# A change to a kernel

A Trainium2 kernel in raw Bass for eight cores. Each change is traced through the code before it is run; then its result is given, and at the end why.

## The inputs

From the reference program:

~~~python
D_MODEL = 2048
BATCH = 2
SEQ = 4096
DEPTH = 1
HEAD_DIM = 128
ATTN_WIDTH = D_MODEL // 2
CONV_WIDTH = D_MODEL - ATTN_WIDTH
N_Q_HEADS = ATTN_WIDTH // HEAD_DIM
N_KV_HEADS = max(1, N_Q_HEADS // 4)
KV_WIDTH = N_KV_HEADS * HEAD_DIM
WINDOW = 128
BLOCK = 128
CONV_K = 3
D_FF = ((8 * D_MODEL // 3 + 255) // 256) * 256
EPS = 1e-6
NEG_INF = -1e30
SPLIT_SIZES = (ATTN_WIDTH, KV_WIDTH, KV_WIDTH, CONV_WIDTH, CONV_WIDTH, CONV_WIDTH)
IN_WIDTH = sum(SPLIT_SIZES)
def setup_inputs(seed: int = 0) -> dict:
    key = jax.random.key(seed)
    ks = jax.random.split(key, 17)
    f32 = jnp.float32
    nrm = lambda k, shape, sc: jax.random.normal(k, shape, f32) * sc
    gain = lambda k, shape: 1.0 + 0.02 * jax.random.normal(k, shape, f32)
    return {
        "x": jax.random.normal(ks[0], (BATCH, SEQ, D_MODEL), f32),
        "attn_norm_w": gain(ks[1], (DEPTH, D_MODEL)),
        "w_in": nrm(ks[2], (DEPTH, D_MODEL, IN_WIDTH), D_MODEL ** -0.5),
        "sink_logits": nrm(ks[3], (DEPTH, N_Q_HEADS), 0.5),
        "mix_conv_w": nrm(ks[4], (DEPTH, CONV_K, CONV_WIDTH), CONV_K ** -0.5),
        "mix_conv_b": nrm(ks[5], (DEPTH, CONV_WIDTH), 0.02),
        "attn_out_norm_w": gain(ks[6], (DEPTH, ATTN_WIDTH)),
        "conv_out_norm_w": gain(ks[7], (DEPTH, CONV_WIDTH)),
        "w_out": nrm(ks[8], (DEPTH, D_MODEL, D_MODEL), D_MODEL ** -0.5),
        "ffn_norm_w": gain(ks[9], (DEPTH, D_MODEL)),
        "w_gate": nrm(ks[10], (DEPTH, D_MODEL, D_FF), D_MODEL ** -0.5),
        "w_up": nrm(ks[11], (DEPTH, D_MODEL, D_FF), D_MODEL ** -0.5),
        "ffn_conv_w": nrm(ks[12], (DEPTH, CONV_K, D_FF), CONV_K ** -0.5),
        "ffn_conv_b": nrm(ks[13], (DEPTH, D_FF), 0.02),
        "w_down": nrm(ks[14], (DEPTH, D_FF, D_MODEL), D_FF ** -0.5),
        "final_norm_w": gain(ks[15], (D_MODEL,)),
    }
~~~

## The kernel

This version passes the check below. Parts that the changes do not touch are left out, as marked.

~~~python
import numpy as np
import concourse.bass as bass
import concourse.mybir as mybir
from concourse.bass_utils import run_bass_kernel_spmd
F32 = mybir.dt.float32
BF16 = mybir.dt.bfloat16
AF = mybir.ActivationFunctionType
ALU = mybir.AluOpType
D = 2048
S = 4096
NB = 2
TOK = 1024
HALO = 129
EXT = TOK + 2 * HALO
NQ = TOK + 2
DFF = 5632
NCH = DFF // 128
GRP = 11
NGRP = NCH // GRP
INW = 4608
EPS = 1e-6
MASK = 1.0e30
NPAR = 282
SMALL = 0
A0 = 2688
XRES = A0
H2T = XRES + 65664
MIXT = H2T + 32832
REST = MIXT + 32832
ARENA = REST + 78476
H1T = A0
QT = H1T + 41024
KT = QT + 16416
VTOK = KT + 5632
SQ = VTOK + 5632
RSTDBC = SQ + 16416
SBUF = RSTDBC + 5120
assert SBUF + 3080 <= RSTDBC + 8208
R1BC = RSTDBC + 8208
assert R1BC + 5136 <= MIXT
KRAW = SQ
VRAW = KRAW + 10256
assert VRAW + 11264 <= R1BC
NXB = 12
WBUF = REST
R2 = REST + 32768
UBUF = R2
CUBUF = UBUF + 4116
YCV = CUBUF + 4116
R1SQ = YCV + 4104
PBUF = R2 + 16452
PN = PBUF + 3080
PT = PN + 2304
BIAS2 = PT + 1536
Q9 = BIAS2 + 1032
BIAST = Q9 + 32
KMASK = BIAST + 6144
SQC = KMASK + 520
assert SQC + 12312 <= ARENA
ACC1 = R2
SQX = ACC1 + 5632
LN1 = SQX
assert SQX + 3 * 2568 <= PBUF
ACT0 = MIXT
WDB = ACT0 + 45056
GBUF = WDB + 22528
ABUF = GBUF + 4108
R2BC = ABUF + 4104
SEG = 342
GUB = REST + 49152
assert R2BC + 4104 <= GUB
SM_IDENT = 0
SM_ONES = 256
SM_PAR = 512
SM_ST = 1640
SM_HF = 2144
SM_EPS = 2152
SM_ONESF = 2160
SEGX = [(0, 640), (640, 642)]
KP = [0, 320, 640, 961]
KN = [320, 320, 321, 321]
VT = [[0, 1, 2, 3, 4], [5, 6, 7, 8, 9, 10]]
W_BLOCKS = [128 * hh for hh in range(8)]
for _g in range(8):
    W_BLOCKS += [3584 + 128 * _g, 2560 + 128 * _g, 1536 + 128 * _g]
NSEG = 3 * len(W_BLOCKS)
NATT = 66
NL = 258
AO = 8
P_AW, P_CW, P_MW0, P_MW1, P_MW2, P_MB, P_SINK, P_FW0 = 0, 8, 16, 24, 32, 40, 48, 56
P_FW1, P_FW2, P_FB = P_FW0 + 44, P_FW0 + 88, P_FW0 + 132
ST_MIN, ST_DEN, ST_RCP, ST_NSINK, ST_R1 = 0, 3, 6, 9, 19
P_W2, P_WF, P_W1, P_SINK2 = P_FB + 44, P_FB + 60, P_FB + 76, P_FB + 92
OUT_BANK = (4, 0)
GATE_BANK = 4
DOWN_BANKS = (2, 3, 7)
PARTS = [(0, 512), (512, 256), (768, 128), (896, 128)]
def _ranges(c0, n):
    out = []
    off = 0
    while n > 0:
        m = min(512, n)
        out.append((c0, m, off))
        c0 += m
        off += m
        n -= m
    return out
def seg_cols(b, k):
    if b < 8 or (b - 8) % 3 == 2:
        return 128 + SEG * k, SEG
    return 127 + (SEG + 1) * k, SEG + 1
def adds_to(p):
    return (p + 1) - 1 - (1 if p >= 16 else 0)
def att(n):
    g, r = n // 33, n % 33
    if r == 32:
        return 4 * g, 9, 8, NL
    return 4 * g + r // 8, r % 8 + 1, 128, 384
def sinks_to(n):
    return sum(1 for q in range(n + 1) if att(q)[1] in (1, 2, 9))
EDGE = {1: (0, 129, 0), 2: (0, 1, 128), 8: (257, 127, 130), 9: (129, 129, 130)}
def edges_to(n):
    return sum(1 for q in range(n + 1) if att(q)[1] in EDGE)
def part_units(p):
    t0, nt = PARTS[p]
    r = 512 // nt
    return [(j * r, r) for j in range(16 // r)]
def slot_count(i):
    return i // 8 + (1 if i % 8 >= 4 else 0)
def gslot(c, k):
    return (2 * c + k + 3) % 6
class Mem:
    def __init__(self, arena, ps):
        self.arena = arena
        self.ps = ps
        cv = self.view
        self.ident = cv(SM_IDENT, [128], BF16)
        self.ones = cv(SM_ONES, [128], BF16)
        self.par = cv(SM_PAR, [NPAR], F32)
        self.st = cv(SM_ST, [126], F32)
        self.hf = cv(SM_HF, [2], F32)
        self.onesf = cv(SM_ONESF, [128], F32)
        self.epsT = cv(SM_EPS, [1], F32)
        self.h1T = cv(H1T, [16, EXT], BF16)
        self.h1flat = cv(H1T, [16 * EXT], BF16)
        self.qT = cv(QT, [8, NQ], BF16)
        self.kT = cv(KT, [2, 1408], BF16)
        self.vtok = cv(VTOK, [11, 256], BF16)
        self.vraw = cv(VRAW, [11, 256], F32)
        self.diag = cv(KRAW, [10, 128], F32)
        self.diag2 = cv(KRAW + 5120, [2], F32)
        self.sq = cv(SQ, [8, NQ], BF16)
        self.rstdbc = cv(RSTDBC, [2, NQ], F32)
        self.r1bc = cv(R1BC, [1284], F32)
        self.kraw = cv(KRAW, [2, EXT], F32)
        self.xb = [cv(MIXT + 2568 * i, [642], F32) for i in range(NXB)]
        self.mixT = cv(MIXT, [16, NQ], BF16)
        self.wob = cv(WBUF, [8, 16, 128], BF16)
        self.wkv = cv(WBUF, [16, 512], BF16)
        self.u_sb = cv(UBUF, [1029], F32)
        self.cu = cv(CUBUF, [1029], F32)
        self.ycv = cv(YCV, [1026], F32)
        self.r1sq = cv(R1SQ, [1029], F32)
        self.bias2 = cv(BIAS2, [2, NL], BF16)
        self.q9 = cv(Q9, [2, 8], BF16)
        self.pf = [cv(PBUF, [385], F32), cv(PBUF + 1540, [385], F32)]
        self.sb = [cv(SBUF, [385], F32), cv(SBUF + 1540, [385], F32)]
        self.pn = [cv(PN + 768 * i, [384], BF16) for i in range(3)]
        self.pt = [cv(PT, [3, 128], BF16), cv(PT + 768, [3, 128], BF16)]
        self.biasT = cv(BIAST, [8, 384], BF16)
        self.kmask = cv(KMASK, [260], BF16)
        self.sqc = cv(SQC, [6, NQ], BF16)
        self.acc1 = cv(ACC1, [1408], F32)
        self.sqx = [cv(SQX + 2568 * i, [642], F32) for i in range(3)]
        self.ln1 = cv(LN1, [1284], F32)
        self.xres = cv(XRES, [16, NQ], F32)
        self.h2T = cv(H2T, [16, NQ], BF16)
        self.sqt = cv(GBUF, [NQ], F32)
        self.acc = cv(ABUF, [NQ], F32)
        self.r2bc = cv(R2BC, [NQ], F32)
        self.actb = [cv(ACT0, [GRP, 1024], BF16), cv(ACT0 + 22528, [GRP, 1024], BF16)]
        self.gub = cv(GUB, [6, 16, 128], BF16)
        self.wdb = [cv(WDB, [GRP, 512], BF16), cv(WDB + 11264, [GRP, 512], BF16), cv(ACT0, [GRP, 512], BF16),
                    cv(ACT0 + 11264, [GRP, 512], BF16)]
        self.gbuf = cv(GBUF, [NQ + 1], F32)
        self.abuf = cv(ABUF, [1024], F32)
        self.sq3 = [cv(GBUF, [512], F32), cv(GBUF + 2048, [512], F32)]
        self.acc3 = [cv(ABUF, [512], F32), cv(ABUF + 2048, [512], F32)]
        self.r3bc = [cv(R2BC, [512], F32), cv(R2BC + 2048, [512], F32)]
        self.yt = [None, cv(H2T, [16, 256], F32), cv(H2T + 16384, [16, 128], F32), cv(H2T + 24576, [16, 128], F32)]
    def view(self, off, shape, dtype):
        n = int(np.prod(shape))
        sz = 2 if dtype == BF16 else 4
        assert off % 4 == 0
        w = (n * sz + 3) // 4
        assert off + 4 * w <= ARENA, (off, shape)
        ap = self.arena[:, off // 4: off // 4 + w]
        if dtype == BF16:
            ap = ap.bitcast(BF16)[:, 0:n]
        if len(shape) == 2:
            ap = ap.rearrange("p (a b) -> p a b", a=shape[0], b=shape[1])
        elif len(shape) == 3:
            ap = ap.rearrange("p (a b c) -> p a b c", a=shape[0], b=shape[1], c=shape[2])
        return ap
    def psb(self, bank):
        return self.ps[:, bank * 512:(bank + 1) * 512].bitcast(BF16).rearrange("p (a b) -> p a b", a=8, b=128)
    def thirds(self, bank, lo, n):
        return self.ps[:, bank * 512:(bank + 3) * 512].rearrange("p (a b) -> p a b", a=3, b=512)[:, :, lo:lo + n]
    def sq_conv(self, g):
        return self.sqc[:, g, :] if g < 6 else self.sq[:, g - 6, :]
    def xpart(self, p, dc, r):
        t0, nt = PARTS[p]
        return self.xres[:, dc:dc + r, 1 + t0:1 + t0 + nt]
class Sems:
    def __init__(self, nc):
# ... lines 216 to 253 left out
        self.rcp = s("rcp")
        self.pn = s("pn")
        self.t_mm = s("t_mm")
        self.ptc = s("ptc")
        self.pv_mm = s("pv_mm")
        self.ave = s("ave")
# ... lines 260 to 286 left out
def build_program():
    nc = bass.Bass("TRN2", target_bir_lowering=False)
    dt = {}
    dt["xA"] = nc.dram_tensor("xA", [16, 128, 640], F32, kind="ExternalInput").ap()
    dt["xB"] = nc.dram_tensor("xB", [16, 128, 642], F32, kind="ExternalInput").ap()
    dt["w_kv"] = nc.dram_tensor("w_kv", [8, 128, 1024], F32, kind="ExternalInput").ap()
    dt["w_in"] = nc.dram_tensor("w_in", [36, 128, 2048], F32, kind="ExternalInput").ap()
    dt["w_out"] = nc.dram_tensor("w_out", [16, 128, 2048], F32, kind="ExternalInput").ap()
    dt["w_gate"] = nc.dram_tensor("w_gate", [NCH, 128, 2048], F32, kind="ExternalInput").ap()
    dt["w_up"] = nc.dram_tensor("w_up", [NCH, 128, 2048], F32, kind="ExternalInput").ap()
    dt["w_down"] = nc.dram_tensor("w_down", [16, 128, GRP * 512], F32, kind="ExternalInput").ap()
    dt["xT"] = nc.dram_tensor("xT", [16, 128, NQ], F32, kind="ExternalInput").ap()
    dt["params"] = nc.dram_tensor("params", [128, NPAR], F32, kind="ExternalInput").ap()
    dt["kmask"] = nc.dram_tensor("kmask", [128, 260], F32, kind="ExternalInput").ap()
    dt["hflag"] = nc.dram_tensor("hflag", [128, 2], F32, kind="ExternalInput").ap()
    dt["biast"] = nc.dram_tensor("biast", [128, 8 * 384], F32, kind="ExternalInput").ap()
    dt["bias2"] = nc.dram_tensor("bias2", [8, 2 * NL], F32, kind="ExternalInput").ap()
    dt["ident"] = nc.dram_tensor("ident", [128, 128], F32, kind="ExternalInput").ap()
    dt["y"] = nc.dram_tensor("y", [128, 16 * TOK], F32, kind="ExternalOutput").ap()
    m = Mem(nc.alloc_sbuf_tensor("arena", [128, ARENA // 4], F32), nc.alloc_psum_tensor("ps", [128, 4096], F32))
# ... lines 307 to 342 left out
    e.wait_ge(s.d_out, 16 * 4 * len(PARTS))
def pool_program(e, dt, m, s):
    def load_win(i):
        sl = i % 8
        if i < 6:
            e.wait_ge(s.sq1, 30 if i == 4 else 32)
        elif i < 12:
            e.wait_ge(s.v_mm, 2)
        else:
            e.wait_ge(s.seg_mm, 3 * (i - 11))
        e.dma_start(out=m.wob[:, sl].rearrange("p a b -> p (a b)"), in_=dt["w_in"][W_BLOCKS[i - 4] // 128]).then_inc(s.d_wb[sl], 16)
    def load_wo(dc):
        sl = (36 + dc) % 8
        if dc < 8:
            e.wait_ge(s.seg_mm, 3 * (25 + dc))
        else:
            e.wait_ge(s.o_mm, dc - 7)
        e.dma_start(out=m.wob[:, sl].rearrange("p a b -> p (a b)"), in_=dt["w_out"][dc]).then_inc(s.d_wb[sl], 16)
    def load_gu(h):
        c, k = h // 2, h % 2
        src = dt["w_gate"] if k == 0 else dt["w_up"]
        if h >= 6:
            e.wait_ge(s.g_mm if k == 0 else s.up_mm, c - 2)
        sl = gslot(c, k)
        e.dma_start(out=m.gub[:, sl].rearrange("p a b -> p (a b)"), in_=src[c]).then_inc(s.d_gu[sl], 16)
    def load_wd(k):
        b = k % 2 if k < 14 else k - 12
        if k >= 14:
            e.wait_ge(s.dn_mm, 8 * 12)
        elif k >= 2:
            e.wait_ge(s.dn_mm, 8 * (k - 1))
        e.dma_start(out=m.wdb[b].rearrange("p a b -> p (a b)"), in_=dt["w_down"][k]).then_inc(s.d_wd[b], 16)
    for q in range(8):
        if q >= 2:
            e.wait_ge(s.sq1, 2 * q - 3)
        e.dma_start(out=m.wkv[:, 2 * q:2 * q + 2, :].rearrange("p a b -> p (a b)"), in_=dt["w_kv"][q]).then_inc(s.d_wk[q], 16)
    e.dma_start(out=m.ident, in_=dt["ident"][:, :]).then_inc(s.d_id, 16)
    e.dma_start(out=m.kmask, in_=dt["kmask"][:, :]).then_inc(s.d_km, 16)
    def probabilities(n):
        hq, i, nq, nk = att(n)
        e.wait_ge(s.rcp, n + 1)
        if n >= 3:
            e.wait_ge(s.t_mm, n - 2)
        e.tensor_scalar_mul(out=m.pn[n % 3][0:nq, 0:nk], in0=m.pf[n % 2][0:nq, 0:nk],
                            scalar1=m.st[0:nq, ST_RCP + n % 3:ST_RCP + n % 3 + 1]).then_inc(s.pn, 1)
    for i in range(4, 12):
        load_win(i)
        if i == 6:
            e.dma_start(out=m.biasT.rearrange("p a b -> p (a b)"), in_=dt["biast"][:, :]).then_inc(s.d_bt, 16)
            e.dma_start(out=m.bias2[0:8].rearrange("p a b -> p (a b)"), in_=dt["bias2"][:, :]).then_inc(s.d_b2, 16)
    for x in range(3, NSEG + 1):
        if x % 3 == 0:
            i = 11 + x // 3
            if i < 36:
                load_win(i)
            else:
                load_wo(i - 36)
        if 0 <= x - AO - 1 < NATT:
            probabilities(x - AO - 1)
    for dc in range(8, 16):
        load_wo(dc)
    for h in range(6):
        load_gu(h)
    e.wait_ge(s.o_mm, 16)
    load_wd(0)
    load_wd(1)
    def after_chunk(c):
        for h in range(2 * (c + 3), min(2 * (c + 4), 2 * NCH)):
            load_gu(h)
    for c in range(GRP):
        after_chunk(c)
    for gi in range(1, NGRP):
        after_chunk(gi * GRP)
        for k in range(4 * gi - 2, 4 * gi + 1):
            load_wd(k)
        for cl in range(1, GRP):
            after_chunk(gi * GRP + cl)
            if cl == 1:
                load_wd(4 * gi + 1)
            if gi == NGRP - 1 and cl in (2, 3):
                load_wd(4 * gi + cl)
    for p in range(len(PARTS)):
        u0 = sum(len(part_units(q)) for q in range(p))
        for j in range(1, len(part_units(p)) - (1 if p == 3 else 0)):
            u = u0 + j
            e.wait_ge(s.sq3s, u + 1)
            if u - p - 1 > 0:
                e.wait_ge(s.acc3s, u - p - 1)
            e.tensor_tensor(out=m.acc3[p % 2], in0=m.acc3[p % 2], in1=m.sq3[u % 2], op=ALU.add).then_inc(s.acc3s, 1)
    e.wait_ge(s.xw, 4)
    e.wait_ge(s.r3, 9)
    nt = PARTS[3][1]
    e.tensor_tensor(out=m.yt[3][:, 12:16, :], in0=m.xpart(3, 12, 4), in1=m.r3bc[1][:, 0:nt].unsqueeze(1).to_broadcast([128, 4, nt]),
                    op=ALU.mult).then_inc(s.yp, 1)
def pe_program(e, m, s):
    ps = m.ps
    def x_piece(p):
        if p % 2 == 0:
            e.wait_ge(s.xcd, p // 2 + 1)
        else:
            e.wait_ge(s.xca, p // 2 + 1)
    def kv_chunk(sg, kc):
        x_piece(16 * sg + kc)
        if sg == 0 and kc % 2 == 0:
            e.wait_ge(s.d_wk[kc // 2], 16)
        for g in range(2):
            if sg == 1 and kc == 0:
                e.wait_ge(s.kraw, g + 1)
            for h in range(2):
# ... lines 452 to 458 left out
        for jj in order if sg == 1 else [q for q in order if q < 5]:
            j = VT[sg][jj]
            if sg == 1 and kc == 0 and jj in (0, 4):
                e.wait_ge(s.vout, 1 if jj == 0 else 2)
            nk = 2 if j == 10 and kc == 15 else 128
            c0 = 4 * 512 + 256 * jj
            ins = e.matmul(ps[0:nk, c0:c0 + 256], lhsT=m.h1flat[:, kc * EXT + 128 * j:kc * EXT + 128 * j + nk],
                           rhs=m.wkv[:, kc, 256:512], start=(kc == 0 and jj % 2 == 0), stop=(kc == 15 and jj % 2 == 0))
        if kc == 15:
            ins.then_inc(s.v_mm, 1)
    def x_sums():
        e.wait_ge(s.acc1, 30)
        e.wait_ge(s.vout, 4)
        for k in range(4):
            ins = e.matmul(ps[:, (4 + k) * 512:(4 + k) * 512 + 321], lhsT=m.onesf, rhs=m.acc1[:, 321 * k:321 * (k + 1)],
                           start=True, stop=True)
        ins.then_inc(s.st1_mm, 1)
    def seg(x):
        b, k = x // 3, x % 3
        c0, n = seg_cols(b, k)
        bk = x % 4
        if k == 0:
            e.wait_ge(s.d_wb[(b + 4) % 8], 16 * slot_count(b + 4))
        if x < 4:
            e.wait_ge(s.kraw, 3 if x < 2 else 4)
        else:
            e.wait_ge(s.seg_ev, x - 3)
        for kc in range(16):
            ins = e.matmul(ps[:, bk * 512:bk * 512 + n], lhsT=m.wob[:, (b + 4) % 8, kc, :], rhs=m.h1T[:, kc, c0:c0 + n],
                           start=(kc == 0), stop=(kc == 15))
        ins.then_inc(s.seg_mm, 1)
    def scores(n):
        hq, i, nq, nk = att(n)
        c0, k0 = 128 * (i - 1), 128 * (i - 1)
        bk = 4 + n % 2
        if n == 0:
            e.wait_ge(s.r1, 1)
            e.wait_ge(s.kn, 2)
            e.wait_ge(s.d_id, 16)
        if i == 1:
            e.wait_ge(s.seg_ev, 3 * (hq + 1))
        if i == 9:
            e.wait_ge(s.q9, hq // 4 + 1)
        if n >= 2:
            e.wait_ge(s.sadd, n - 1)
        q = m.qT[:, hq, c0:c0 + nq] if i < 9 else m.q9[:, hq // 4, :]
        ins = e.matmul(ps[0:nq, bk * 512:bk * 512 + nk], lhsT=q, rhs=m.kT[:, hq // 4, k0:k0 + nk], start=True, stop=True)
        ins.then_inc(s.s_mm, 1)
    def turn(n):
        hq, i, nq, nk = att(n)
        e.wait_ge(s.pn, n + 1)
        if n >= 1:
            e.wait_ge(s.ptc, n)
        for kb in range(3):
            ins = e.transpose(out=m.psb(6)[:, kb, 0:nq], in_=m.pn[n % 3][0:nq, 128 * kb:128 * kb + 128],
                              identity=m.ident[0:nq, 0:nq])
        ins.then_inc(s.t_mm, 1)
    def mix_values(n):
        hq, i, nq, nk = att(n)
        g = hq // 4
        if n == 0:
            e.wait_ge(s.vn, 1)
        e.wait_ge(s.ptc, n + 1)
        if n >= 1:
            e.wait_ge(s.ave, 2 * n)
        for kb in range(3):
            j = i - 1 + kb
            nt = 128 if j < 10 else 2
            ins = e.matmul(ps[:, 7 * 512:7 * 512 + nq], lhsT=m.vtok[0:nt, j, 128 * g:128 * g + 128], rhs=m.pt[n % 2][0:nt, kb, 0:nq],
                           start=(kb == 0), stop=(kb == 2))
        ins.then_inc(s.pv_mm, 1)
    def column_sums(half, k, bk):
        for c in range(8):
            ins = e.matmul(ps[:, bk * 512:bk * 512 + SEG], lhsT=m.ones, rhs=(m.sq[:, c, :] if half == 0 else m.sq_conv(c))[:, k * SEG:(k + 1) * SEG],
                           start=(c == 0), stop=(c == 7))
        ins.then_inc(s.st_mm, 1)
    def out_mm(dc, kc, k):
        bk = OUT_BANK[dc % 2] + k
        return e.matmul(ps[:, bk * 512:bk * 512 + SEG], lhsT=m.wob[:, (36 + dc) % 8, kc, :],
                        rhs=m.mixT[:, kc, k * SEG:(k + 1) * SEG], start=(kc == 0), stop=(kc == 15))
    e.wait_ge(s.consts, 1)
    for sg in range(2):
        for kc in range(16):
            kv_chunk(sg, kc)
    for x in range(NSEG):
        if 0 <= x - AO < NATT:
            scores(x - AO)
        if 0 <= x - AO - 3 < NATT:
            turn(x - AO - 3)
        if 0 <= x - AO - 4 < NATT:
            mix_values(x - AO - 4)
        if x == NATT + AO + 5:
            e.wait_ge(s.ave, 2 * NATT)
            for k in range(3):
                column_sums(0, k, 4 + k)
        if x == 1:
            x_sums()
        seg(x)
    e.wait_ge(s.mixn, 8)
    e.wait_ge(s.d_wb[4], 16 * slot_count(36))
    for k in range(3):
        for kc in range(8):
            out_mm(0, kc, k)
    for k, bk in enumerate((7, 3, 2)):
        e.wait_ge(s.bo, 2 * (21 + k) + 1)
        e.wait_ge(s.seg_ev, NSEG)
        column_sums(1, k, bk)
    e.wait_ge(s.d_wb[5], 16 * slot_count(37))
    for k in range(3):
        if k == 2:
            e.wait_ge(s.st_ln, 7)
        for kc in range(8):
            out_mm(1, kc, k)
    for kc in range(8, 16):
        e.wait_ge(s.mixn, kc + 1)
        for dc in range(2):
            for k in range(3):
                ins = out_mm(dc, kc, k)
            if kc == 15:
                ins.then_inc(s.o_mm, 1)
    for dc in range(2, 16):
        e.wait_ge(s.d_wb[(36 + dc) % 8], 16 * slot_count(36 + dc))
        e.wait_ge(s.o_add, dc - 1)
        for kc in range(16):
            for k in range(3):
                ins = out_mm(dc, kc, k)
        ins.then_inc(s.o_mm, 1)
    def gate(c):
        sl = gslot(c, 0)
        e.wait_ge(s.d_gu[sl], 16 * (c // 3 + 1))
        if c == 0:
            e.wait_ge(s.o_add, 15)
        else:
# ... lines 592 to 599 left out
    def column_sums2():
        e.wait_ge(s.acc2, 15)
        for k in range(3):
            bk = DOWN_BANKS[k]
            ins = e.matmul(ps[:, bk * 512:bk * 512 + SEG], lhsT=m.onesf, rhs=m.acc[:, k * SEG:(k + 1) * SEG],
                           start=True, stop=True)
        ins.then_inc(s.st2_mm, 1)
    def up(c):
        sl = gslot(c, 1)
        e.wait_ge(s.d_gu[sl], 16 * ((2 * c + 1) // 6 + 1))
        if c >= 1:
            e.wait_ge(s.f2, 6 * c)
        rg = _ranges(0, 1024)
        for kc in range(16):
            for (cc, w, off) in rg:
                ins = e.matmul(ps[:, off:off + w], lhsT=m.gub[:, sl, kc, :], rhs=m.h2T[:, kc, cc:cc + w],
                               start=(kc == 0), stop=(kc == 15))
        ins.then_inc(s.up_mm, 1)
# ... lines 618 to 636 left out
    def part_sums(p):
# ... lines 638 to 642 left out
        for q in range(r):
            ins = e.matmul(ps[:, p * 512:p * 512 + nt], lhsT=m.onesf, rhs=m.acc3[p % 2][:, q * nt:(q + 1) * nt],
                           start=(q == 0), stop=(q == r - 1 and not last))
        if last:
            e.wait_ge(s.sq3s, units)
# ... lines 648 to 651 left out
    def last_down():
# ... lines 653 to 655 left out
        for p in range(len(PARTS)):
            t0, nt = PARTS[p]
            for j, (dc0, r) in enumerate(part_units(p)):
# ... lines 659 to 661 left out
                for q in range(r):
                    dc = dc0 + q
                    b = dc // 4
                    f0 = 128 * (dc % 4)
                    if p == 0 and dc % 4 == 0:
                        e.wait_ge(s.d_wd[b], 16 * 7 if b < 2 else 16)
                    for kc in range(GRP):
                        if u == 0 and kc == GRP - 1:
                            e.wait_ge(s.f2, 6 * NCH)
                        ins = e.matmul(ps[:, bk * 512 + q * nt:bk * 512 + (q + 1) * nt], lhsT=m.wdb[b][:, kc, f0:f0 + 128],
                                       rhs=m.actb[ab][:, kc, t0:t0 + nt], start=(kc == 0), stop=(kc == GRP - 1))
                ins.then_inc(s.dn_mm, 1)
                u += 1
                if j == 1 and p >= 1:
                    part_sums(p - 1)
        part_sums(len(PARTS) - 1)
# ... lines 678 to 691 left out
def act_program(e, m, s):
    ps, st, par = m.ps, m.st, m.par
    def x_piece(p):
        sg, kc = p // 16, p % 16
        c0, n = SEGX[sg]
        xb = m.xb[p % NXB][:, 0:n]
        e.wait_ge(s.d_xb[p % NXB], 16 * (p // NXB + 1))
        if kc > 0 and p >= 3 and adds_to(p - 3) > 0:
            e.wait_ge(s.acc1, adds_to(p - 3))
        e.activation(out=m.acc1[:, c0:c0 + n] if kc == 0 else m.sqx[p % 3][:, 0:n], in_=xb, func=AF.Square).then_inc(s.sq1, 1)
        if p % 2 == 1:
            e.activation(out=m.h1T[:, kc, c0:c0 + n], in_=xb, func=AF.Copy, scale=par[:, P_W1 + kc:P_W1 + kc + 1]).then_inc(s.xca, 1)
    def k_out(sg):
        e.wait_ge(s.k_mm, sg + 1)
        n = KN[2 * sg]
        c0 = KP[2 * sg]
        for g in range(2):
            src = ps[:, 2 * g * 512:(2 * g + 2) * 512].rearrange("p (a b) -> p a b", a=2, b=512)[:, :, 0:n]
            e.activation(out=m.kraw[:, g, c0:c0 + 2 * n].rearrange("p (a b) -> p a b", a=2, b=n), in_=src, func=AF.Copy).then_inc(s.kraw, 1)
    def x_scales():
        e.wait_ge(s.st1_mm, 1)
        src = ps[:, 4 * 512:8 * 512].rearrange("p (a b) -> p a b", a=4, b=512)[:, :, 0:321]
        e.activation(out=m.ln1.rearrange("p (a b) -> p a b", a=4, b=321), in_=src, func=AF.Ln, scale=1.0 / D, bias=m.epsT).then_inc(s.r1, 1)
        e.wait_ge(s.r1, 1)
        e.activation(out=m.r1bc, in_=m.ln1, func=AF.Exp, scale=-0.5).then_inc(s.r1, 1)
        e.activation(out=m.r1sq, in_=m.ln1[:, 127:1156], func=AF.Exp, scale=-1.0).then_inc(s.r1, 1)
    def v_scaled():
        e.wait_ge(s.diag, 4)
        for j in range(11):
            nk = 128 if j < 10 else 2
            ins = e.activation(out=m.vtok[0:nk, j, :], in_=m.vraw[0:nk, j, :], func=AF.Copy, scale=st[0:nk, ST_R1 + j:ST_R1 + j + 1])
        ins.then_inc(s.vn, 1)
    def exp_scores(n):
        hq, i, nq, nk = att(n)
        e.wait_ge(s.smin, n + 1)
        if n >= 2:
            e.wait_ge(s.pn, n - 1)
        e.activation(out=m.pf[n % 2][0:nq, 0:nk + 1], in_=m.sb[n % 2][0:nq, 0:nk + 1], func=AF.Exp, scale=-1.0,
                     bias=st[0:nq, ST_MIN + n % 3:ST_MIN + n % 3 + 1],
                     accum_out=st[0:nq, ST_DEN + n % 3:ST_DEN + n % 3 + 1]).then_inc(s.s_exp, 1)
    def turned_out(n):
        hq, i, nq, nk = att(n)
        e.wait_ge(s.t_mm, n + 1)
        if n >= 2:
            e.wait_ge(s.pv_mm, n - 1)
        e.activation(out=m.pt[n % 2][:, :, 0:nq], in_=m.psb(6)[:, 0:3, 0:nq], func=AF.Copy).then_inc(s.ptc, 1)
    def values_out(n):
        hq, i, nq, nk = att(n)
        c0 = 128 * (i - 1)
        e.wait_ge(s.pv_mm, n + 1)
        if i == 9:
            for h in range(4):
                ins = e.activation(out=m.mixT[:, hq + h, 1024:1026], in_=ps[:, 7 * 512 + 2 * h:7 * 512 + 2 * h + 2], func=AF.Copy,
                                   scale=par[:, P_AW + hq + h:P_AW + hq + h + 1])
            ins.then_inc(s.ave, 1)
            e.activation(out=m.sq[:, hq:hq + 4, 1024:1026], in_=ps[:, 7 * 512:7 * 512 + 8].rearrange("p (a b) -> p a b", a=4, b=2),
                         func=AF.Square).then_inc(s.ave, 1)
            return
        e.activation(out=m.mixT[:, hq, c0:c0 + nq], in_=ps[:, 7 * 512:7 * 512 + nq], func=AF.Copy,
                     scale=par[:, P_AW + hq:P_AW + hq + 1]).then_inc(s.ave, 1)
        e.activation(out=m.sq[:, hq, c0:c0 + nq], in_=ps[:, 7 * 512:7 * 512 + nq], func=AF.Square).then_inc(s.ave, 1)
    def middle_tap(g):
        e.wait_ge(s.seg_ev, 3 * (8 + 3 * g) + 6)
        if g >= 1:
            e.wait_ge(s.bo, 6 * g)
        e.activation(out=m.ycv, in_=m.cu[:, 1:1027], func=AF.Identity, scale=par[:, P_MW1 + g:P_MW1 + g + 1],
                     bias=par[:, P_MB + g:P_MB + g + 1]).then_inc(s.tap1, 1)
    def conv_out(g, k):
        c0 = SEG * k
        e.wait_ge(s.seg_ev, 3 * (8 + 3 * g) + 7 + k)
        e.activation(out=m.sq_conv(g)[:, c0:c0 + SEG], in_=m.ycv[:, c0:c0 + SEG], func=AF.Square).then_inc(s.bo, 1)
        e.activation(out=m.mixT[:, 8 + g, c0:c0 + SEG], in_=m.ycv[:, c0:c0 + SEG], func=AF.Copy,
                     scale=par[:, P_CW + g:P_CW + g + 1]).then_inc(s.bo, 1)
    e.wait_ge(s.consts, 1)
    e.wait_ge(s.d_par, 16)
    for p in range(17):
        x_piece(p)
    k_out(0)
    for p in range(17, 32):
        x_piece(p)
    k_out(1)
    x_scales()
    for x in range(NSEG + 1):
        if x == AO - 2:
            v_scaled()
        if 0 <= x - AO - 3 < NATT:
            turned_out(x - AO - 3)
        if 0 <= x - AO - 4 < NATT:
            values_out(x - AO - 4)
        if 0 <= x - AO < NATT:
            exp_scores(x - AO)
        if x == NATT + AO + 6:
            e.wait_ge(s.st_mm, 3)
            e.activation(out=m.rstdbc[:, 0, :].rearrange("p (a b) -> p a b", a=3, b=SEG), in_=m.thirds(4, 0, SEG), func=AF.Ln,
                         scale=1.0 / 1024, bias=m.epsT).then_inc(s.st_ln, 1)
            e.wait_ge(s.st_ln, 1)
            e.activation(out=m.rstdbc[:, 0, :], in_=m.rstdbc[:, 0, :], func=AF.Exp, scale=-0.5).then_inc(s.st_ln, 1)
        if x > 24 and (x - 24) % 9 == 0:
            conv_out((x - 24) // 9 - 1, 0)
            conv_out((x - 24) // 9 - 1, 1)
        if x > 25 and (x - 24) % 9 == 1 or x == NSEG:
            conv_out((x - 24) // 9 - 1, 2)
        if x >= 24 and (x - 24) % 9 == 6:
            middle_tap((x - 24) // 9)
    for k, bk in enumerate((7, 3, 2)):
        e.wait_ge(s.st_mm, 3 + k + 1)
        e.activation(out=m.rstdbc[:, 1, SEG * k:SEG * (k + 1)], in_=ps[:, bk * 512:bk * 512 + SEG], func=AF.Ln,
                     scale=1.0 / 1024, bias=m.epsT).then_inc(s.st_ln, 1)
        e.wait_ge(s.st_ln, 3 + 2 * k)
        e.activation(out=m.rstdbc[:, 1, SEG * k:SEG * (k + 1)], in_=m.rstdbc[:, 1, SEG * k:SEG * (k + 1)], func=AF.Exp,
                     scale=-0.5).then_inc(s.st_ln, 1)
    for dc in range(16):
        e.wait_ge(s.o_add, dc + 1)
        if dc >= 2:
            e.wait_ge(s.acc2, dc - 1)
        e.activation(out=m.acc if dc == 0 else m.sqt, in_=m.xres[:, dc, :], func=AF.Square).then_inc(s.sq2, 1)
        if dc == 0:
            e.wait_ge(s.mixn, 16)
        w2 = par[:, P_W2 + dc:P_W2 + dc + 1]
        e.activation(out=m.h2T[:, dc, 0:1025], in_=m.xres[:, dc, 1:1026], func=AF.Copy, scale=w2)
        e.activation(out=m.h2T[:, dc, 1025:1026], in_=m.xres[:, dc, 0:1], func=AF.Copy, scale=w2).then_inc(s.h2c, 1)
    e.wait_ge(s.st2_mm, 1)
    e.activation(out=m.sqt[:, 0:2 * SEG].rearrange("p (a b) -> p a b", a=2, b=SEG),
                 in_=ps[:, 2 * 512:4 * 512].rearrange("p (a b) -> p a b", a=2, b=512)[:, :, 0:SEG], func=AF.Ln, scale=1.0 / D,
                 bias=m.epsT).then_inc(s.r2, 1)
    e.activation(out=m.sqt[:, 2 * SEG:NQ], in_=ps[:, 7 * 512:7 * 512 + SEG], func=AF.Ln, scale=1.0 / D,
                 bias=m.epsT).then_inc(s.r2, 1)
    e.wait_ge(s.r2, 2)
    e.activation(out=m.r2bc[:, 0:1025], in_=m.sqt[:, 1:1026], func=AF.Exp, scale=-0.5).then_inc(s.r2, 1)
    e.activation(out=m.r2bc[:, 1025:1026], in_=m.sqt[:, 0:1], func=AF.Exp, scale=-0.5).then_inc(s.r2, 1)
    for c in range(NCH):
        e.wait_ge(s.f2, 6 * c + 2)
        e.activation(out=m.abuf, in_=m.gbuf[:, 1:1025], func=AF.Identity, scale=par[:, P_FW1 + c:P_FW1 + c + 1],
                     bias=par[:, P_FB + c:P_FB + c + 1]).then_inc(s.f1, 1)
        e.wait_ge(s.f2, 6 * c + 4)
        e.activation(out=m.abuf, in_=m.abuf, func=AF.Silu).then_inc(s.f1, 1)
    def part_scales(p):
        t0, nt = PARTS[p]
        rr = m.r3bc[p % 2][:, 0:nt]
        r3 = ps[:, p * 512:p * 512 + nt]
        e.wait_ge(s.st3_mm, p + 1)
        e.activation(out=rr, in_=r3, func=AF.Ln, scale=1.0 / D, bias=m.epsT).then_inc(s.r3, 1)
        e.wait_ge(s.r3, 2 * p + 1)
        e.activation(out=r3, in_=rr, func=AF.Exp, scale=-0.5).then_inc(s.r3, 1)
        if p == 3:
            e.wait_ge(s.r3, 8)
            e.activation(out=rr, in_=rr, func=AF.Exp, scale=-0.5).then_inc(s.r3, 1)
    u = 0
    for p in range(len(PARTS)):
        t0, nt = PARTS[p]
        for j, (dc0, r) in enumerate(part_units(p)):
            e.wait_ge(s.dn_add, 96 + u + 1)
            if j == 0 and p >= 2:
                e.wait_ge(s.st3_mm, p - 1)
            used = u - p - (1 if j == 1 else 2)
            if j >= 1 and used > 0:
                e.wait_ge(s.acc3s, used)
            dst = m.acc3[p % 2] if j == 0 else m.sq3[u % 2]
            e.activation(out=dst.rearrange("p (a b) -> p a b", a=r, b=nt), in_=m.xpart(p, dc0, r), func=AF.Square).then_inc(s.sq3s, 1)
            if p == 3:
                e.wait_ge(s.sq3s, u + 1)
                for dc in range(dc0, dc0 + r):
                    x = m.xres[:, dc, 1 + t0:1 + t0 + nt]
                    ins = e.activation(out=x, in_=x, func=AF.Copy, scale=par[:, P_WF + dc:P_WF + dc + 1])
                ins.then_inc(s.xw, 1)
            u += 1
            if j == 1 and p >= 1:
                part_scales(p - 1)
    part_scales(len(PARTS) - 1)
def dve_program(e, m, s):
    ps, st, par = m.ps, m.st, m.par
    def x_piece(p):
        sg, kc = p // 16, p % 16
        c0, n = SEGX[sg]
        if p % 2 == 0:
            e.wait_ge(s.d_xb[p % NXB], 16 * (p // NXB + 1))
            e.tensor_scalar_mul(out=m.h1T[:, kc, c0:c0 + n], in0=m.xb[p % NXB][:, 0:n],
                                scalar1=par[:, P_W1 + kc:P_W1 + kc + 1]).then_inc(s.xcd, 1)
        if kc >= 1:
            e.wait_ge(s.sq1, p + 1)
            if adds_to(p) >= 2:
                e.wait_ge(s.acc1, adds_to(p) - 1)
            e.tensor_tensor(out=m.acc1[:, c0:c0 + n], in0=m.acc1[:, c0:c0 + n], in1=m.sqx[p % 3][:, 0:n], op=ALU.add).then_inc(s.acc1, 1)
    def v_out(sg):
        e.wait_ge(s.v_mm, sg + 1)
        j0, nj = VT[sg][0], len(VT[sg])
        e.tensor_copy(out=m.vraw[:, j0:j0 + 4, :].rearrange("p a b -> p (a b)"), in_=ps[:, 4 * 512:6 * 512]).then_inc(s.vout, 1)
        e.tensor_copy(out=m.vraw[:, j0 + 4:j0 + nj, :].rearrange("p a b -> p (a b)"),
                      in_=ps[:, 6 * 512:6 * 512 + 256 * (nj - 4)]).then_inc(s.vout, 1)
    def seg_out(x):
        b, k = x // 3, x % 3
        c0, n = seg_cols(b, k)
        src = ps[:, (x % 4) * 512:(x % 4) * 512 + n]
        e.wait_ge(s.seg_mm, x + 1)
        if b < 8:
            if x == 0:
                e.wait_ge(s.r1, 2)
            e.scalar_tensor_tensor(out=m.qT[:, b, SEG * k:SEG * (k + 1)], in0=src, scalar=-float(128 ** -0.5),
                                   in1=m.r1bc[:, c0:c0 + n], op0=ALU.mult, op1=ALU.mult).then_inc(s.seg_ev, 1)
            return
        kind = (b - 8) % 3
        o = n * k
        if kind == 0:
            if b == 8:
                e.wait_ge(s.r1, 3)
            e.tensor_tensor(out=m.u_sb[:, o:o + n], in0=src, in1=m.r1sq[:, o:o + n], op=ALU.mult).then_inc(s.seg_ev, 1)
        elif kind == 1:
            if k == 0:
                e.wait_ge(s.seg_ev, x)
            e.tensor_tensor(out=m.cu[:, o:o + n], in0=src, in1=m.u_sb[:, o:o + n], op=ALU.mult).then_inc(s.seg_ev, 1)
        else:
            if k == 0:
                e.wait_ge(s.tap, 3 * ((b - 8) // 3 + 1))
            e.tensor_tensor(out=m.ycv[:, o:o + n], in0=src, in1=m.ycv[:, o:o + n], op=ALU.mult).then_inc(s.seg_ev, 1)
    def score_min(n):
        hq, i, nq, nk = att(n)
        c0 = (4 + n % 2) * 512
        sb = m.sb[n % 2]
        if n == 0:
            e.wait_ge(s.d_bt, 16)
            e.wait_ge(s.d_b2, 16)
            e.wait_ge(s.d_km, 16)
            e.wait_ge(s.nsink, 1)
        e.wait_ge(s.s_mm, n + 1)
        if n >= 2:
            e.wait_ge(s.s_exp, n - 1)
        ns = ST_NSINK + (hq if i < 9 else 8 + hq // 4)
        if i <= 2 or i == 9:
            e.tensor_copy(out=sb[0:nq, nk:nk + 1], in_=st[0:nq, ns:ns + 1]).then_inc(s.sinkc, 1)
        bias = m.biasT[0:nq, hq, :] if i < 9 else m.bias2[0:8, hq // 4, :]
        e.tensor_tensor(out=sb[0:nq, 0:nk], in0=ps[0:nq, c0:c0 + nk], in1=bias, op=ALU.add).then_inc(s.sadd, 1)
        if i <= 2 or i == 9:
            e.wait_ge(s.sinkc, sinks_to(n))
        e.wait_ge(s.sadd, n + 1)
        if i in EDGE:
            o, w, k = EDGE[i]
            e.tensor_tensor(out=sb[0:nq, o:o + w], in0=sb[0:nq, o:o + w], in1=m.kmask[0:nq, k:k + w], op=ALU.add).then_inc(s.sedge, 1)
            e.wait_ge(s.sedge, edges_to(n))
        e.tensor_scalar(out=sb[0:nq, 0:nk + 1], in0=sb[0:nq, 0:nk + 1], scalar1=1.0, scalar2=None, op0=ALU.mult, op1=ALU.min,
                        accum_out=st[0:nq, ST_MIN + n % 3:ST_MIN + n % 3 + 1]).then_inc(s.smin, 1)
    def reciprocal(n):
        hq, i, nq, nk = att(n)
        e.wait_ge(s.s_exp, n + 1)
        if n >= 3:
            e.wait_ge(s.pn, n - 2)
        e.reciprocal(out=st[0:nq, ST_RCP + n % 3:ST_RCP + n % 3 + 1], in_=st[0:nq, ST_DEN + n % 3:ST_DEN + n % 3 + 1]).then_inc(s.rcp, 1)
    def token_scales():
        r = st[:, ST_R1:ST_R1 + 10]
        e.wait_ge(s.d_id, 16)
        e.wait_ge(s.kn, 2)
        e.tensor_tensor(out=m.diag, in0=m.r1bc[:, 0:1280].rearrange("p (a b) -> p a b", a=10, b=128),
                        in1=m.ident.unsqueeze(1).to_broadcast([128, 10, 128]), op=ALU.mult).then_inc(s.diag, 1)
        e.tensor_tensor(out=m.diag2[0:2, :], in0=m.r1bc[0:2, 1280:1282], in1=m.ident[0:2, 0:2], op=ALU.mult).then_inc(s.diag, 1)
        e.wait_ge(s.diag, 2)
        e.tensor_reduce(out=r, in_=m.diag, axis=mybir.AxisListType.X, op=ALU.add).then_inc(s.diag, 1)
        e.tensor_reduce(out=st[0:2, ST_R1 + 10:ST_R1 + 11], in_=m.diag2[0:2, :], axis=mybir.AxisListType.X, op=ALU.add).then_inc(s.diag, 1)
    def first_tap(g):
        e.wait_ge(s.tap1, g + 1)
        e.scalar_tensor_tensor(out=m.ycv, in0=m.cu[:, 0:1026], scalar=par[:, P_MW0 + g:P_MW0 + g + 1], in1=m.ycv,
                               op0=ALU.mult, op1=ALU.add).then_inc(s.tap, 1)
    def last_tap(g):
        e.wait_ge(s.tap, 3 * g + 1)
        e.scalar_tensor_tensor(out=m.ycv, in0=m.cu[:, 2:1028], scalar=par[:, P_MW2 + g:P_MW2 + g + 1], in1=m.ycv,
                               op0=ALU.mult, op1=ALU.add).then_inc(s.tap, 1)
    def row_scale(g):
        e.wait_ge(s.tap, 3 * g + 2)
        e.tensor_tensor(out=m.ycv, in0=m.ycv, in1=m.r1bc[:, 128:128 + NQ], op=ALU.mult).then_inc(s.tap, 1)
    def norm_mix(half, c):
        cc = half * 8 + c
        e.tensor_tensor(out=m.mixT[:, cc, :], in0=m.mixT[:, cc, :], in1=m.rstdbc[:, half, :], op=ALU.mult).then_inc(s.mixn, 1)
    e.memset(m.ones, 1.0)
    e.memset(m.onesf, 1.0)
    e.memset(m.acc1[:, EXT:1408], 0.0)
    e.memset(m.kT[:, :, EXT:1408], 0.0)
    e.memset(m.epsT, EPS).then_inc(s.consts, 1)
    e.wait_ge(s.d_par, 16)
    e.tensor_scalar_mul(out=st[:, ST_NSINK:ST_NSINK + 8], in0=par[:, P_SINK:P_SINK + 8], scalar1=-1.0)
    e.tensor_scalar_mul(out=st[:, ST_NSINK + 8:ST_NSINK + 10], in0=par[:, P_SINK2:P_SINK2 + 2], scalar1=-1.0).then_inc(s.nsink, 1)
    for p in range(17):
        x_piece(p)
    v_out(0)
    for p in range(17, 32):
        x_piece(p)
    v_out(1)
    for x in range(NSEG + 1):
        ph = (x - 24) % 9
        conv = x >= 24
        if x >= 1 and not (conv and ph >= 7):
            seg_out(x - 1)
        if x == 4:
            for g in range(2):
                e.tensor_tensor(out=m.kT[:, g, 0:EXT], in0=m.kraw[:, g, :], in1=m.r1bc[:, 0:EXT], op=ALU.mult).then_inc(s.kn, 1)
        if x in (12, 24):
            g = x // 12 - 1
            e.wait_ge(s.seg_ev, x)
            e.tensor_copy(out=m.q9[:, g, :].rearrange("p (a b) -> p a b", a=4, b=2), in_=m.qT[:, 4 * g:4 * g + 4, 1024:1026]).then_inc(s.q9, 1)
        if x == 5:
            token_scales()
        if 0 <= x - AO < NATT:
            score_min(x - AO)
        if 0 <= x - AO - 1 < NATT:
            reciprocal(x - AO - 1)
        if conv and x < NSEG and ph == 6:
            first_tap((x - 24) // 9)
        if conv and ph == 7:
            last_tap((x - 24) // 9)
        if conv and ph == 8:
            row_scale((x - 24) // 9)
            seg_out(x - 2)
            seg_out(x - 1)
        c = x - (NATT + AO + 7)
        if 0 <= c < 8:
            if c == 0:
                e.wait_ge(s.st_ln, 2)
                e.wait_ge(s.ave, 2 * NATT)
            norm_mix(0, c)
    e.wait_ge(s.st_ln, 8)
    e.wait_ge(s.bo, 2 * 24)
    for c in range(8):
        norm_mix(1, c)
    for dc in range(16):
        e.wait_ge(s.d_xr[dc], 16)
        e.wait_ge(s.o_mm, dc + 1)
        x3 = m.xres[:, dc, :].rearrange("p (a b) -> p a b", a=3, b=SEG)
        e.tensor_tensor(out=x3, in0=m.thirds(OUT_BANK[dc % 2], 0, SEG), in1=x3, op=ALU.add).then_inc(s.o_add, 1)
        if dc >= 1:
            e.wait_ge(s.sq2, dc + 1)
            if dc >= 2:
                e.wait_ge(s.acc2, dc - 1)
            e.tensor_tensor(out=m.acc, in0=m.acc, in1=m.sqt, op=ALU.add).then_inc(s.acc2, 1)
    e.wait_ge(s.d_hf, 16)
    e.wait_ge(s.r2, 4)
    e.tensor_tensor(out=m.r2bc[:, 1024:1026], in0=m.r2bc[:, 1024:1026], in1=m.hf, op=ALU.mult).then_inc(s.r2m, 1)
    e.wait_ge(s.r2m, 1)
    def chunk(c):
        a, g = m.abuf, m.gbuf
        ab, cl = (c // GRP) % 2, c % GRP
        e.wait_ge(s.g_mm, c + 1)
        left = (GATE_BANK + 2) * 512 + SEG - 1
        e.tensor_tensor(out=g[:, 0:1], in0=ps[:, left:left + 1], in1=m.r2bc[:, 1025:1026], op=ALU.mult).then_inc(s.f2, 1)
        e.tensor_tensor(out=g[:, 1:1027].rearrange("p (a b) -> p a b", a=3, b=SEG), in0=m.thirds(GATE_BANK, 0, SEG),
                        in1=m.r2bc.rearrange("p (a b) -> p a b", a=3, b=SEG), op=ALU.mult).then_inc(s.f2, 1)
        e.wait_ge(s.f1, 2 * c + 1)
        e.scalar_tensor_tensor(out=a, in0=g[:, 0:1024], scalar=par[:, P_FW0 + c:P_FW0 + c + 1], in1=a,
                               op0=ALU.mult, op1=ALU.add).then_inc(s.f2, 1)
        e.wait_ge(s.f2, 6 * c + 3)
        e.scalar_tensor_tensor(out=a, in0=g[:, 2:1026], scalar=par[:, P_FW2 + c:P_FW2 + c + 1], in1=a,
                               op0=ALU.mult, op1=ALU.add).then_inc(s.f2, 1)
        e.wait_ge(s.f1, 2 * c + 2)
        e.tensor_tensor(out=a, in0=a, in1=m.r2bc[:, 0:1024], op=ALU.mult).then_inc(s.f2, 1)
        e.wait_ge(s.f2, 6 * c + 5)
        e.wait_ge(s.up_mm, c + 1)
        if c >= 2 * GRP and cl == 0:
            e.wait_ge(s.dn_mm, 32 * (c // GRP - 1))
        e.tensor_tensor(out=m.actb[ab][:, cl, :], in0=ps[:, 0:1024], in1=a, op=ALU.mult).then_inc(s.f2, 1)
    def add_down(gi):
        for dc in range(16):
            for half in range(2):
                u = (gi * 16 + dc) * 2 + half
                bk = DOWN_BANKS[u % 3]
                xr = m.xres[:, dc, 1 + 512 * half:513 + 512 * half]
                e.wait_ge(s.dn_mm, u + 1)
                e.tensor_tensor(out=xr, in0=ps[:, bk * 512:(bk + 1) * 512], in1=xr, op=ALU.add).then_inc(s.dn_add, 1)
    def final_scale(p, dc):
        t0, nt = PARTS[p]
        x = m.xres[:, dc, 1 + t0:1 + t0 + nt]
        e.scalar_tensor_tensor(out=x if p == 0 else m.yt[p][:, dc, :], in0=ps[:, p * 512:p * 512 + nt],
                               scalar=par[:, P_WF + dc:P_WF + dc + 1], in1=x, op0=ALU.mult, op1=ALU.mult).then_inc(s.yo, 1)
    def final_quarter(q):
        nt = PARTS[3][1]
        e.wait_ge(s.xw, q + 1)
        e.tensor_tensor(out=m.yt[3][:, 4 * q:4 * q + 4, :], in0=ps[:, 3 * 512:3 * 512 + nt].unsqueeze(1).to_broadcast([128, 4, nt]),
                        in1=m.xpart(3, 4 * q, 4), op=ALU.mult).then_inc(s.yo, 1)
    def add_last():
        u = 0
        for p in range(len(PARTS)):
# ... lines 1068 to 1070 left out
            for j, (dc0, r) in enumerate(units):
# ... lines 1072 to 1076 left out
                u += 1
                if p >= 1 and j >= 2:
                    if j == 2:
                        e.wait_ge(s.r3, 2 * p)
# ... lines 1081 to 1095 left out
_CACHE = {}
def _host_tables():
    slopes = 2.0 ** (-(np.arange(1, 9)))
    rel = np.arange(384)[None, :] - 128 - np.arange(128)[:, None]
    T = np.empty((128, 8, 384), np.float32)
    for h in range(8):
        T[:, h, :] = np.where(np.abs(rel) <= 128, slopes[h] * np.abs(rel), MASK)
    T2 = np.stack([T[0:2, 4 * g:4 * g + 4, 0:NL].transpose(1, 0, 2).reshape(8, NL) for g in range(2)], axis=1)
    return T.reshape(128, 8 * 384), np.ascontiguousarray(T2).reshape(8, 2 * NL)
# ... lines 1105 to 1125 left out
    def blocks(w, kc, n):
        g = w.reshape(w.shape[0] // (128 * kc), kc, 128, w.shape[1] // n, n)
        return np.ascontiguousarray(g.transpose(0, 3, 2, 1, 4)).reshape(-1, 128, kc * n)
# ... lines 1129 to 1139 left out
    for core in range(8):
# ... lines 1141 to 1163 left out
    for core in range(8):
# ... lines 1165 to 1171 left out
~~~

## The check

Each version is built for the chip and then run in the instruction-level simulator with its race detector on. The run must end, and the outputs must be finite and agree with the reference within bounds. A version can fail by a data race, a semaphore race, a deadlock, NaN or inf, wrong values, a read of memory that it has not written, or a refusal by the build. The simulator fills memory that was never written with NaN and refuses most reads of bytes that still belong to an earlier tile.

## Change 1, to the kernel above

~~~diff
--- before.py
+++ after.py
@@ -50,7 +50,7 @@
 R1SQ = YCV + 4104
 PBUF = R2 + 16452
 PN = PBUF + 3080
-PT = PN + 2304
+PT = PN + 3072
 BIAS2 = PT + 1536
 Q9 = BIAS2 + 1032
 BIAST = Q9 + 32
@@ -165,7 +165,7 @@
         self.q9 = cv(Q9, [2, 8], BF16)
         self.pf = [cv(PBUF, [385], F32), cv(PBUF + 1540, [385], F32)]
         self.sb = [cv(SBUF, [385], F32), cv(SBUF + 1540, [385], F32)]
-        self.pn = [cv(PN + 768 * i, [384], BF16) for i in range(3)]
+        self.pn = [cv(PN + 768 * i, [384], BF16) for i in range(4)]
         self.pt = [cv(PT, [3, 128], BF16), cv(PT + 768, [3, 128], BF16)]
         self.biasT = cv(BIAST, [8, 384], BF16)
         self.kmask = cv(KMASK, [260], BF16)
@@ -381,9 +381,9 @@
     def probabilities(n):
         hq, i, nq, nk = att(n)
         e.wait_ge(s.rcp, n + 1)
-        if n >= 3:
-            e.wait_ge(s.t_mm, n - 2)
-        e.tensor_scalar_mul(out=m.pn[n % 3][0:nq, 0:nk], in0=m.pf[n % 2][0:nq, 0:nk],
+        if n >= 4:
+            e.wait_ge(s.t_mm, n - 3)
+        e.tensor_scalar_mul(out=m.pn[n % 4][0:nq, 0:nk], in0=m.pf[n % 2][0:nq, 0:nk],
                             scalar1=m.st[0:nq, ST_RCP + n % 3:ST_RCP + n % 3 + 1]).then_inc(s.pn, 1)
     for i in range(4, 12):
         load_win(i)
@@ -507,10 +507,10 @@
     def turn(n):
         hq, i, nq, nk = att(n)
         e.wait_ge(s.pn, n + 1)
-        if n >= 1:
-            e.wait_ge(s.ptc, n)
+        if n >= 2:
+            e.wait_ge(s.ptc, n - 1)
         for kb in range(3):
-            ins = e.transpose(out=m.psb(6)[:, kb, 0:nq], in_=m.pn[n % 3][0:nq, 128 * kb:128 * kb + 128],
+            ins = e.transpose(out=m.psb(6)[:, 4 * (n % 2) + kb, 0:nq], in_=m.pn[n % 4][0:nq, 128 * kb:128 * kb + 128],
                               identity=m.ident[0:nq, 0:nq])
         ins.then_inc(s.t_mm, 1)
     def mix_values(n):
@@ -543,11 +543,11 @@
     for x in range(NSEG):
         if 0 <= x - AO < NATT:
             scores(x - AO)
-        if 0 <= x - AO - 3 < NATT:
-            turn(x - AO - 3)
         if 0 <= x - AO - 4 < NATT:
-            mix_values(x - AO - 4)
-        if x == NATT + AO + 5:
+            turn(x - AO - 4)
+        if 0 <= x - AO - 5 < NATT:
+            mix_values(x - AO - 5)
+        if x == NATT + AO + 6:
             e.wait_ge(s.ave, 2 * NATT)
             for k in range(3):
                 column_sums(0, k, 4 + k)
@@ -734,7 +734,7 @@
         e.wait_ge(s.t_mm, n + 1)
         if n >= 2:
             e.wait_ge(s.pv_mm, n - 1)
-        e.activation(out=m.pt[n % 2][:, :, 0:nq], in_=m.psb(6)[:, 0:3, 0:nq], func=AF.Copy).then_inc(s.ptc, 1)
+        e.activation(out=m.pt[n % 2][:, :, 0:nq], in_=m.psb(6)[:, 4 * (n % 2):4 * (n % 2) + 3, 0:nq], func=AF.Copy).then_inc(s.ptc, 1)
     def values_out(n):
         hq, i, nq, nk = att(n)
         c0 = 128 * (i - 1)
@@ -774,13 +774,15 @@
     for x in range(NSEG + 1):
         if x == AO - 2:
             v_scaled()
-        if 0 <= x - AO - 3 < NATT:
-            turned_out(x - AO - 3)
+        if x >= 24 and (x - 24) % 9 == 6:
+            middle_tap((x - 24) // 9)
         if 0 <= x - AO - 4 < NATT:
-            values_out(x - AO - 4)
+            turned_out(x - AO - 4)
+        if 0 <= x - AO - 5 < NATT:
+            values_out(x - AO - 5)
         if 0 <= x - AO < NATT:
             exp_scores(x - AO)
-        if x == NATT + AO + 6:
+        if x == NATT + AO + 7:
             e.wait_ge(s.st_mm, 3)
             e.activation(out=m.rstdbc[:, 0, :].rearrange("p (a b) -> p a b", a=3, b=SEG), in_=m.thirds(4, 0, SEG), func=AF.Ln,
                          scale=1.0 / 1024, bias=m.epsT).then_inc(s.st_ln, 1)
@@ -791,8 +793,6 @@
             conv_out((x - 24) // 9 - 1, 1)
         if x > 25 and (x - 24) % 9 == 1 or x == NSEG:
             conv_out((x - 24) // 9 - 1, 2)
-        if x >= 24 and (x - 24) % 9 == 6:
-            middle_tap((x - 24) // 9)
     for k, bk in enumerate((7, 3, 2)):
         e.wait_ge(s.st_mm, 3 + k + 1)
         e.activation(out=m.rstdbc[:, 1, SEG * k:SEG * (k + 1)], in_=ps[:, bk * 512:bk * 512 + SEG], func=AF.Ln,
@@ -999,7 +999,7 @@
             row_scale((x - 24) // 9)
             seg_out(x - 2)
             seg_out(x - 1)
-        c = x - (NATT + AO + 7)
+        c = x - (NATT + AO + 8)
         if 0 <= c < 8:
             if c == 0:
                 e.wait_ge(s.st_ln, 2)
~~~

### Trace

1. The hunks in order.
 - `PT = PN + 3072`: PT, BIAS2, Q9, BIAST, KMASK and SQC move up by 768 bytes.
 - `self.pn`: four slots of 768 bytes.
 - `probabilities`: slot `n % 4`, wait `t_mm >= n - 3` from n = 4.
 - `turn`: wait `ptc >= n - 1` from n = 2, output blocks `4 * (n % 2) + kb` of PSUM bank 6, input `pn[n % 4]`.
 - PE loop: `turn` at lag 4, `mix_values` at lag 5, half-0 `column_sums` at x = NATT+AO+6 = 80.
 - `turned_out`: reads blocks `4 * (n % 2)` to +3 of bank 6.
 - ACT loop: `middle_tap` moves ahead of `turned_out`; lags 4 and 5; `st_ln` work at x = 81.
 - DVE loop: `norm_mix(0, c)` from x = 82.

2. Space, in bytes from REST: R2 32768, PBUF 49220, PN 52300, PT 55372, BIAS2 56908, Q9 57940, BIAST 57972, KMASK 64116, SQC 64636, end 76948. ARENA is REST + 78476, so `assert SQC + 12312 <= ARENA` holds with 1528 spare. The fourth pn slot ends at 52300 + 3072 = 55372, exactly PT. All offsets stay multiples of 4.

3. Do later tenants collide with the moved tables? `gub` covers REST+49152 to +73728. `load_gu(0)` follows `load_wo(15)`, which waits `o_mm >= 8`; PE has by then passed `column_sums(1, ...)`, the last reader of `sqc`. That overlay is ordered. Before attention, `acc1`, `sqx` and `ln1` end below PBUF, so the new slot had no earlier user there.

4. Does `turn` read unwritten pn columns? It reads 384 columns, while an i = 9 tile writes only 258 columns of 8 rows. The first such tile is n = 32, slot 0, which full tiles n = 0, 4, ..., 28 wrote before. The next is n = 65, slot 1, also written many times. Stale values land in `pt` rows above 2 of kb = 2, and `nt = 2` when j = 10 keeps them out of the matmul.

5. Reuse of pn: `probabilities(4)` writes slot 0 after `t_mm >= 1`, i.e. after `turn(0)`. In general n waits for `turn(n - 4)`, the previous reader of that slot. ST_RCP still rotates by 3 under `reciprocal`'s `pn >= n - 2`, and pf by 2 under `exp_scores`' `pn >= n - 1`. These close.

6. Can the new lags deadlock? PE at x runs `scores(x-8)`, `turn(x-12)`, `mix_values(x-13)`. `turn(0)` at x = 12 needs pn = 1, which Pool issues at its x = 9, after a load waiting only `seg_mm >= 9`. `probabilities(n)` at Pool x = n+9 needs `turn(n-4)`, PE x = n+8. ACT at x waits in `turned_out(x-12)` on the same PE iteration, whose waits reach back to earlier ACT work. `mix_values(n)` at x = n+13 needs `turned_out(n)`, ACT x = n+12. The last trips are `turn(65)` at 77, `mix_values(65)` at 78, `column_sums` at 80, the logs at 81, and `norm_mix` at 82 to 89, all below NSEG = 96. No cycle appears.

7. The moved `middle_tap(0)` at x = 30 waits `seg_ev >= 30`, which DVE posts by `seg_out(29)` at the start of its x = 30, needing `seg(29)`. None of that depends on ACT's `turned_out(18)`. For g >= 1 the `bo >= 6 * g` count comes from `conv_out(g-1, 2)` at x = 25 + 9g, earlier than 30 + 9g. The move closes.

8. Now bank 6. Blocks 0–2 and 4–6 of `psb(6)` fit within its eight, so addresses of tiles n and n-1 are disjoint. Both halves nevertheless lie in the same 2 KiB bank and, for full tiles, on all 128 partitions. Question: may PE write one half while ACT reads the other? The Trainium skill's page on PSUM states that a TensorE write and a ScalarE read in one bank and quadrant at once raise PSUM_COLLISION, disjoint columns included, and asks for guarding by bank and quadrant, not address.

9. First trips. `turn(0)` at x = 12 makes t_mm 1. ACT's `turned_out(0)` waits `t_mm >= 1` and then reads blocks 0–2. PE goes on: `seg(12)`, then at x = 13 `scores(5)` and `turn(1)`. `turn(1)` waits `pn >= 2` and, because n < 2, nothing on ptc. `mix_values(0)`, which waits `ptc >= 1`, is issued after `turn(1)`. The pn chain goes to `exp_scores(1)`, ACT x = 9, ahead of `turned_out(0)` at ACT x = 12.

10. Could another wait on PE supply the order indirectly? Take a middle trip, `turn(20)` at x = 32, against `turned_out(19)` at ACT x = 31.
 - `turn(20)` has `ptc >= 19`, which is `turned_out(18)`.
 - `mix_values(18)` at x = 31 has `ptc >= 19` and `ave >= 36`, i.e. `values_out(17)` at ACT x = 30.
 - `scores(24)` needs `sadd >= 23`, i.e. `score_min(22)`, which needs `s_exp >= 21`, i.e. `exp_scores(20)` at ACT x = 28.
 - `seg(31)` needs `seg_ev >= 28`, i.e. `seg_out(27)`, DVE x = 28, whose ACT prerequisites are earlier still.
 - `pn >= 21` goes back to `exp_scores(20)`, ACT x = 28.
 None reaches `turned_out(19)`. In the other direction, `turned_out(19)` waits `t_mm >= 20`, which is `turn(19)`, so nothing places it after `turn(20)` either. The old `ptc >= n` was what ordered the pair; the new `ptc >= n - 1` orders only the same half two tiles back.

11. The remaining PSUM accesses: `mix_values` in bank 7 keeps `ave >= 2 * n`. Scores in banks 4 and 5 keep `sadd >= n - 1`. `column_sums(0, k, 4 + k)` waits `ave >= 132`, which comes after `turned_out(65)` on ACT through the pt dependency. pt slots keep `pv_mm >= n - 1`. The transposes here are bank 6's only TensorE writes during attention and accumulate nothing, so clearing the bank's bits harms no open group.

12. Weighing: space, slots and progress hold. One fault remains: from n = 1 onward the transposes into bank 6 and the ACT copy of the preceding tile out of bank 6 are unordered, a same-bank, same-quadrant pair on two engines. Values would likely be right in a simulator with disjoint addresses, so the expected report is the race detector's bank conflict. The residual doubt is whether it tests PSUM by bank or by bytes.

Verdict before the run: it fails with a data race (chance of passing: 15 in 100).

### Result

The version failed with a data race.

~~~text
PsumBankConflict: PSUM bank conflict (core 0): Activation READ(ps) and the earlier PE WRITE(ps) both use PSUM bank 6, partitions 0-31, and nothing orders them: the earlier instruction is PE instruction #528 and engine Activation is only synchronized with PE instructions through #508.
Prior Instruction I-1361 :  PE Matmult out=[dt.bfloat16@ps_set+6912:[[8192, 128], [1, 128]]] in=[dt.bfloat16@arena_set:[[106246, 128], [1, 128]], dt.bfloat16@arena_set+93798:[[106246, 128], [1, 128]]] start_tensor_calc=True stop_tensor_calc=True is_transpose=True tile_size=(128, 128) tile_position=(0, 0)  update:S[t_mm]++1
Current Instruction I-10224 : ACT Activation out=[dt.bfloat16@arena_set+94694:[[106246, 128], [1, 384]]] in=[dt.bfloat16@ps_set+6144:[[8192, 128], [1, 384]], 0, 1, 0] func=ActivationFunctionType.Copy  update:S[ptc]++1
~~~

## Trying a fix

Steps 8 to 10 found this: PE #528 ends `turn(1)` (blocks 4 to 6); Activation's `turned_out(0)` reads blocks 0 to 2, synchronized only through #508, the end of `turn(0)`. With bank 6 shared, `turn(n)` must again wait for `turned_out(n - 1)`; banks 0 to 5 and 7 are occupied.

~~~diff
--- before.py
+++ after.py
@@ -508,6 +508,6 @@
         hq, i, nq, nk = att(n)
         e.wait_ge(s.pn, n + 1)
-        if n >= 2:
-            e.wait_ge(s.ptc, n - 1)
+        if n >= 1:
+            e.wait_ge(s.ptc, n)
         for kb in range(3):
             ins = e.transpose(out=m.psb(6)[:, 4 * (n % 2) + kb, 0:nq], in_=m.pn[n % 4][0:nq, 128 * kb:128 * kb + 128],
~~~

Each `turn(n)` now follows the copy of tile n - 1, and `t_mm` orders its own copy, so bank 6 has one user at a time. `mix_values(n - 1)` already needs the same `ptc` count later in that PE iteration, and `turned_out(n - 1)` sits one ACT iteration earlier, so no cycle appears. The four slots and longer lags stay. The remaining risk is a left-out reload of memory that the later `mix_values` still reads. Chance of passing: 90 in 100.

The patched version passed the check.

The pass bears out that the restored `ptc >= n` orders the bank 6 pair, and that no left-out reload, raised only as a risk, shows a fault; the patched version was not run on a chip. The patch cures the fault. It gives up the overlap of tile n's transposes with the copy of tile n - 1. The alternating halves stay but are no longer needed; no run tested the other hunks alone.

## Why change 1 failed

The rule that decides the case comes from the Trainium skill's page on PSUM: two engines must be kept apart per bank and quadrant, disjoint columns included. Before the change, `if n >= 1` with `e.wait_ge(s.ptc, n)` in `turn` protected the pair. By that page a chip is harmed too when the two accesses overlap in time: PSUM_COLLISION and mostly wrong data in the colliding read. No chip run was made.

The trace in hindsight. Steps 8 to 10 decided it, and they hold. Step 9's order (`seg(12)`, `scores(5)`, `turn(1)`, with `mix_values(0)` after) gives 16 + 1 + 3 = 20 instructions, the gap from #508 to #528 if waits are not numbered.

The first result settles step 12's doubt: the checker tests by bank, since the halves named do not overlap. Step 12's guess that values would be right was not tested on the failing version. The patched version passes with the spacing of step 2, the slots of step 5 and the lags of step 6 unchanged.

To carry over. When a change splits one PSUM bank into two halves for double buffering and loosens a wait by one tile, check that each engine's access to one half is still ordered with any other engine's access to the other half, as here a TensorE write with a ScalarE read. Disjoint columns of one bank and quadrant still collide when two engines access them at once.
